# A change to a kernel

A Trainium2 kernel in Tile. Each change is traced through the code before it is run; then its result is given, and at the end why.

## The inputs

From the reference program:

~~~python
D_MODEL = 2048
BATCH = 1
SEQ = 256
DEPTH = 1
CHUNK = 64
Q_BLOCK = 128
EPS = 1e-6
MLA_HEADS = 8
MLA_Q_RANK = 512
MLA_KV_RANK = 512
MLA_NOPE = 128
MLA_ROPE = 64
MLA_V = 128
ROPE_THETA = 10000.0
MLA_WIDTH = MLA_HEADS * MLA_V
GLA_HEADS = 4
GLA_DK = 128
GLA_DV = 256
GLA_GATE_RANK = 16
GLA_GATE_NORMALIZER = 16.0
GLA_KEY = GLA_HEADS * GLA_DK
GLA_VAL = GLA_HEADS * GLA_DV
D_FF = 5632
N_MOD = 9
IN_SPLITS = (MLA_Q_RANK, MLA_KV_RANK, MLA_ROPE,
             GLA_KEY, GLA_KEY, GLA_VAL,
             GLA_GATE_RANK, GLA_VAL,
             D_MODEL, D_MODEL)
D_IN = sum(IN_SPLITS)
kernel_name = 'hybrid_mla_gla_macaron_adaln'
~~~

The reference program's inputs, by name, type and shape:

~~~text
x: float32 [1, 256, 2048]
c: float32 [1, 2048]
positions: int32 [1, 256]
w_ada: float32 [1, 2048, 18432]
b_ada: float32 [1, 18432]
g_ffn1: float32 [1, 2048]
w1_a: float32 [1, 2048, 5632]
w3_a: float32 [1, 2048, 5632]
w2_a: float32 [1, 5632, 2048]
g_mix: float32 [1, 2048]
w_in: float32 [1, 2048, 8272]
g_q_lat: float32 [1, 512]
w_uq: float32 [1, 512, 1536]
g_qn: float32 [1, 128]
g_qr: float32 [1, 64]
g_kv_lat: float32 [1, 512]
w_ukv: float32 [1, 512, 2048]
g_kn: float32 [1, 128]
g_kr: float32 [1, 64]
w_gk_up: float32 [1, 16, 512]
b_gk: float32 [1, 512]
g_gla: float32 [1, 256]
w_proj_a: float32 [1, 1024, 2048]
w_proj_b: float32 [1, 1024, 2048]
w_out: float32 [1, 2048, 2048]
g_ffn2: float32 [1, 2048]
w1_b: float32 [1, 2048, 5632]
w3_b: float32 [1, 2048, 5632]
w2_b: float32 [1, 5632, 2048]
g_final: float32 [1, 2048]
~~~

## The kernel

This version passes the check below. Parts that the changes do not touch are left out, as marked.

~~~python
import math
from contextlib import ExitStack, nullcontext
import numpy as np
import concourse.bass as bass
import concourse.tile as tile
from concourse import mybir
from concourse._compat import with_exitstack
F32 = mybir.dt.float32
F32R = mybir.dt.float32r
I32 = mybir.dt.int32
AF = mybir.ActivationFunctionType
ALU = mybir.AluOpType
AX = mybir.AxisListType
PSUM = bass.MemoryType.PSUM
P = 128
D = 2048
S = 256
TB = 2
KT = D // P
DFF = 5632
NC_FF = DFF // 512
H = 8
EPS = 1e-6
NEG = -3.0e38
MAGIC = 1.5 * 2.0 ** 23
INV2PI = [float.fromhex(v) for v in
# ... lines 27 to 32 stand in the diff
    PE, ACT, DVE, POOL, SP = nc.tensor, nc.scalar, nc.vector, nc.gpsimd, nc.sync
    const = ctx.enter_context(tc.tile_pool(name="const", bufs=1))
    wk = ctx.enter_context(tc.tile_pool(name="wk", bufs=2, reuse_waits="tile"))
    raws = ctx.enter_context(tc.tile_pool(name="raws", bufs=3, reuse_waits="tile"))
    hl = ctx.enter_context(tc.tile_pool(name="hl", bufs=6, reuse_waits="tile"))
    hTp = ctx.enter_context(tc.tile_pool(name="hTp", bufs=1, reuse_waits="tile"))
    psA = ctx.enter_context(tc.tile_pool(name="psA", bufs=2, space=PSUM, reuse_waits="tile"))
    psB = ctx.enter_context(tc.tile_pool(name="psB", bufs=4, space=PSUM, reuse_waits="tile"))
    def bank(name):
        return psB.tile([P, 512], F32, tag="bank", name=name)
    def acc_tile(name):
        return psA.tile([P, TB, 512], F32, tag="acc", name=name)
    def wkA(name):
        return wk.tile([P, 1024], F32, tag="wA", name=name)
# ... lines 47 to 55 stand in the diff
    rows = const.tile([P, 160], F32, name="rows")
    posi = const.tile([P, TB], I32, name="posi")
    ab = [const.tile([P, 2 * KT], F32, name=f"ab{i}") for i in range(3)]
    def rstd_of(dst, ss, n, width):
        t = wk.tile([P, 16], F32, tag="st", name="var", bufs=4)
        DVE.tensor_scalar(t[:, :width], ss, scalar1=1.0 / n, scalar2=EPS, op0=ALU.mult, op1=ALU.add)
        POOL.tensor_tensor(dst, t[:, :width], mhalf[:, :width], op=ALU.pow)
    def load_unit(ap, width=2048, pool=None):
        raw = pool() if pool else raws.tile([P, 2048], F32, tag="raw", name="raw")
        SP.dma_start(raw[:, :width], ap)
        return raw
    last_cast = [None]
    def split_raw(raw, src_cols, n):
        res = []
        per = max(1, (src_cols // n) // 2)
        k = 0
        while k * n < src_cols:
            w = min(per * n, src_cols - k * n)
            wh = hl.tile([P, 1024], F32R, tag="wh", name="wh")
            wl = hl.tile([P, 1024], F32R, tag="wl", name="wl")
            src = raw[:, k * n:k * n + w]
            last_cast[0] = ACT.copy(wh[:, :w], src)
            DVE.tensor_tensor(wl[:, :w], src, wh[:, :w].bitcast(F32), op=ALU.subtract)
            for q in range(w // n):
                res.append((wh[:, q * n:(q + 1) * n], wl[:, q * n:(q + 1) * n]))
            k += w // n
        return res
    def unit_parts(ap, nkt, n):
        return split_raw(load_unit(ap, nkt * n), nkt * n, n)
    def mm3(out, xh, xl, wh, wl, start, stop):
        PE.matmul(out, xh, wh, start=start, stop=False)
        PE.matmul(out, xh, wl, start=False, stop=False)
        PE.matmul(out, xl, wh, start=False, stop=stop)
    rate = [0.0, 0.0]
    def gemm(acc, units, n=512, tbm=None, mid=None, hook=None):
        total = sum(u[1] for u in units)
        tbm = tbm or (0, 0)
        i = 0
        held = []
        def run(tb, parts, i, xs, k0):
            for j, (wh, wl) in enumerate(parts):
                xh, xl = xs(k0 + j, tb)
                out = acc[tb][:, :n] if isinstance(acc, list) else acc[:, tb, :n]
                mm3(out, xh, xl, wh, wl, start=(i + j == 0), stop=(i + j == total - 1))
        for ui, (ap, nkt, k0, xs) in enumerate(units):
            if hook and ui in hook:
                hook[ui]()
            parts = unit_parts(ap, nkt, n)
            if tbm[0] <= ui < tbm[1]:
                held.append((parts, i, xs, k0))
                run(0, *held[-1])
                if ui == tbm[1] - 1:
                    if mid:
                        mid()
                    for h in held:
                        run(1, *h)
            else:
                for j, part in enumerate(parts):
                    if hook and j > 0 and ui + j / nkt in hook:
                        hook[ui + j / nkt]()
                    for tb in range(TB):
                        run(tb, [part], i + j, xs, k0 + j)
            i += nkt
            rate[1] += rate[0]
            while rate[1] >= 1.0:
                fill(1)
                rate[1] -= 1.0
        if hook and len(units) in hook:
            hook[len(units)]()
    ada_q = []
    ada_done = set()
    def ada_unit(c_bc, j, kt, pool=None):
        ada_done.add((j, kt))
        raw = load_unit(a["w_ada"][j, kt], pool=pool)
        dst = mod[:, j * 16 + kt:j * 16 + kt + 1]
        DVE.scalar_tensor_tensor(out=raw, in0=raw, scalar=1.0, in1=c_bc, op0=ALU.mult,
                                 op1=ALU.mult, accum_out=dst)
    def fill(k):
        while k > 0 and ada_q:
            ada_q.pop(0)()
            k -= 1
    def need(j, kt):
        while (j, kt) not in ada_done:
            fill(1)
# ... lines 140 to 166 stand in the diff
        need(3 * i, hi - 1)
        need(3 * i + 1, hi - 1)
        t = wk.tile([P, 16], F32, tag="st", name="modt", bufs=4)
        w = hi - lo
        DVE.tensor_tensor(ab[i][:, KT + lo:KT + hi], mod[:, sh + lo:sh + hi],
                          cols[:, C_BADA + sh + lo:C_BADA + sh + hi], op=ALU.add)
        DVE.tensor_tensor(t[:, :w], mod[:, sc + lo:sc + hi],
                          cols[:, C_BADA + sc + lo:C_BADA + sc + hi], op=ALU.add)
        DVE.scalar_tensor_tensor(out=ab[i][:, lo:hi], in0=t[:, :w], scalar=1.0,
                                 in1=cols[:, c_g + lo:c_g + hi], op0=ALU.add, op1=ALU.mult)
    def gate_rows(pool, i, scale, name):
        j = 3 * i + 2
        g = pool.tile([P, D], F32, tag="ring", name=name)
        have = set()
        def cols_of(kg):
            if kg not in have:
                have.add(kg)
                need(j, kg * 4 + 3)
                col = wk.tile([P, 16], F32, tag="st", name="gcol", bufs=4)
                k0 = j * 16 + kg * 4
                DVE.tensor_tensor(col[:, 0:4], mod[:, k0:k0 + 4],
                                  cols[:, C_BADA + k0:C_BADA + k0 + 4], op=ALU.add)
                if scale != 1.0:
                    DVE.tensor_scalar(col[:, 0:4], col[:, 0:4], scalar1=scale, scalar2=None, op0=ALU.mult)
                ps = bank("gate_ps")
                PE.transpose(ps[:4, :P], col[:, 0:4], ident)
                row = wk.tile([4, P], F32, tag="grow", name="gate_row", bufs=1)
                ACT.copy(row, ps[:4, :P])
                dst = a["scratch"][i, kg * 512:(kg + 1) * 512]
                POOL.dma_start(dst.rearrange("(k n) -> k n", k=4), row)
                POOL.dma_start(g[:, kg * 512:(kg + 1) * 512],
                               dst.rearrange("(o n) -> o n", o=1).to_broadcast([P, 512]))
            return g[:, kg * 512:(kg + 1) * 512]
        return cols_of
    ss_t = const.tile([P, TB, 4], F32, name="ss_t")
    rs_t = const.tile([P, TB], F32, name="rs_t")
    def sumsq_chunk(tb, n, eng=ACT):
        j = wkA("junk")
        xv, acc = x_sb[:, tb, n * 512:(n + 1) * 512], ss_t[:, tb, n:n + 1]
        if eng is ACT:
            ACT.activation(j[:, :512], xv, AF.Square, accum_out=acc)
        else:
            DVE.scalar_tensor_tensor(out=j[:, :512], in0=xv, scalar=1.0, in1=xv, op0=ALU.mult,
                                     op1=ALU.mult, accum_out=acc)
    def finish_rstd(tb):
        t = wk.tile([P, 16], F32, tag="st", name="ssum", bufs=4)
        DVE.tensor_reduce(t[:, 0:1], ss_t[:, tb, 0:3], axis=AX.X, op=ALU.add)
        DVE.tensor_scalar(t[:, 1:2], t[:, 0:1], scalar1=1.0 / D, scalar2=EPS, op0=ALU.mult, op1=ALU.add)
        DVE.tensor_scalar(t[:, 2:3], ss_t[:, tb, 3:4], scalar1=1.0 / D, scalar2=t[:, 1:2],
                          op0=ALU.mult, op1=ALU.add)
        POOL.tensor_tensor(rs_t[:, tb:tb + 1], t[:, 2:3], mhalf[:, 0:1], op=ALU.pow)
    def new_hT_tb(tb):
        return (hTp.tile([P, KT, P], F32R, tag=f"hTh{tb}", name="hTh"),
                hTp.tile([P, KT, P], F32R, tag=f"hTl{tb}", name="hTl"))
    def next_hT(i):
        hT = []
        def then(tb):
            hT.append(new_hT_tb(tb))
            for kg in range(4):
                with tc.high_priority() if kg == 0 else nullcontext():
                    norm_T(hT, i, tb, kg * 4, 4)
        return hT, then
    def new_hT():
        return [new_hT_tb(tb) for tb in range(TB)]
    def xs_of(hT):
# ... lines 232 to 244 stand in the diff
        hf = wkB("hf")
        for k in range(nk):
            kt = k0 + k
            o, s_ = hf[:, k * P:(k + 1) * P], ps[:, k * P:(k + 1) * P]
            if k % 2 == 0 and not early:
                DVE.tensor_scalar(o, s_, scalar1=ab[i][:, kt:kt + 1],
                                  scalar2=ab[i][:, KT + kt:KT + kt + 1], op0=ALU.mult, op1=ALU.add)
            else:
                ACT.activation(o, s_, AF.Identity, scale=ab[i][:, kt:kt + 1],
                               bias=ab[i][:, KT + kt:KT + kt + 1])
        hi = hT[tb][0][:, k0:k0 + nk, :]
        lo = hT[tb][1][:, k0:k0 + nk, :]
        hv = hf[:, :w].rearrange("p (k t) -> p k t", k=nk)
        ACT.copy(hi, hv)
        DVE.tensor_tensor(lo, hv, hi.bitcast(F32), op=ALU.subtract)
    def ffn_act(acc1, acc3):
        s = wkA("silu")
        sv = s.rearrange("p (t n) -> p t n", t=TB)
        ACT.activation(sv, acc1, AF.Silu)
        g = wkB("gact")
        DVE.tensor_tensor(g.rearrange("p (t n) -> p t n", t=TB), acc3, sv, op=ALU.mult)
        return g
    def ffn_gT(g, ring, name):
        gT = ring.tile([P, 2, 4, S], F32R, tag="ring", name=name)
        for kk in range(2):
            ps = bank("gT_ps")
            for k in range(2):
                for tb in range(TB):
                    c0 = tb * 512 + (kk * 2 + k) * P
                    PE.transpose(ps[:, k * S + tb * P:k * S + (tb + 1) * P], g[:, c0:c0 + P], ident)
            pv = ps.rearrange("p (k t) -> p k t", k=2)
            hi = gT[:, 0, kk * 2:kk * 2 + 2, :]
            ACT.copy(hi, pv)
            DVE.tensor_tensor(gT[:, 1, kk * 2:kk * 2 + 2, :], pv, hi.bitcast(F32), op=ALU.subtract)
        return gT
    def resid(acc, g, n, tbs, tail=False, then=None):
        with tc.high_priority() if tail and n == 3 else nullcontext():
            resid_ops(acc, g, n, tbs, tail)
# ... lines 283 to 285 left out
    def resid_ops(acc, g, n, tbs, tail):
        nt = len(tbs)
        t = wkA("res")
        tv = t[:, :nt * 512].rearrange("p (t n) -> p t n", t=nt)
        av = acc[tbs[0]].unsqueeze(1) if nt == 1 else acc
        DVE.tensor_tensor(tv, av, g(n).unsqueeze(1).broadcast_to([P, nt, 512]), op=ALU.mult)
        xv = x_sb[:, tbs[0]:tbs[0] + nt, n * 512:(n + 1) * 512]
        DVE.tensor_tensor(xv, xv, tv, op=ALU.add)
        for tb in tbs if tail else ():
            sumsq_chunk(tb, n)
            if n == 3:
                finish_rstd(tb)
    def add_product(units, g, n, tail, then, tbm, hook=None):
        g(n)
        if tail and n == 3:
            y = [bank("y0"), bank("y1")]
            gemm(y, units, tbm=tbm, mid=lambda: resid(y, g, n, [0], True, then))
            resid(y, g, n, [1], True, then)
        else:
            y = acc_tile("y")
            gemm(y, units, hook=hook)
            resid(y, g, n, [0, 1], tail)
    def ffn_down(w2, chunks, gTs, flush, g, tail, after=None, then=None):
        def xs_g(i):
            return lambda k, tb: (gTs[i][:, 0, k, tb * P:(tb + 1) * P],
                                  gTs[i][:, 1, k, tb * P:(tb + 1) * P])
        for n in range(4):
            add_product([(w2[c, n], 4, 0, xs_g(i)) for i, c in enumerate(chunks)], g, n, tail, then,
                        (len(chunks) - 3, len(chunks)), hook={2: flush} if n == 0 else None)
            if after:
                after(n)
    def up_units(w, c, xs):
        return [(w[kg, c], 4, kg * 4, xs) for kg in range(4)]
    def ffn_up(w1, w3, chunks, ring, xs, first=False):
        gTs, late = [], []
        def flush():
            while late:
                gTs.append(ffn_gT(late.pop(0), ring, "gT"))
        for c in chunks:
            a1 = acc_tile("a1")
            gemm(a1, up_units(w1, c, xs), tbm=(0, 3) if first and c == chunks[0] else None)
            flush()
            a3 = acc_tile("a3")
# ... lines 329 to 422 stand in the diff
        def low_tiles():
            while lows:
                k0, n, hf = lows.pop(0)
# ... lines 426 to 527 stand in the diff
            ACT.dma_start(rows[:, 0:128], a["rows"][:, 0:128].to_broadcast([P, 128]))
            ACT.dma_start(rows[:, 128:160], a["freq"].to_broadcast([P, 32]))
        rate[0] = RATE
        g_row = gate_rows(f1r, 0, 0.5, "ga1")
        ffn_down(a["w2_a"], list(range(NPRO)), gTs, lambda: gTs.append(ffn_gT(g_of.pop(NPRO - 1), f1r, "gT")), g_row, False)
        chunks = range(NPRO, NC_FF)
        gTs, flush = ffn_up(a["w1_a"], a["w3_a"], chunks, f1r, xs)
        mod_cols(1, 0, 16, C_GMX)
        hT, then = next_hT(1)
        ffn_down(a["w2_a"], list(chunks), gTs, flush, g_row, True, after=lambda n: fill(1000 if n == 2 else 0),
                 then=then)
        rate[0] = 0.0
    xs = xs_of(hT)
    def parts_T(dst_hi, dst_lo, src):
        ACT.copy(dst_hi, src)
        DVE.tensor_tensor(dst_lo, src, dst_hi.bitcast(F32), op=ALU.subtract)
    def v3(t, n=512):
        return t.rearrange("p (t n) -> p t n", t=TB)[:, :, :n]
    win = a["w_in"]
    def in_units(i):
        return [(win[kg, i], 4, kg * 4, xs) for kg in range(4)]
    I_KV, I_GA, I_GO, I_H, I_GB = 0, 1, 5, 7, 11
    with tc.tile_pool(name="mx", bufs=1, reuse_waits="tile") as mx:
# ... lines 551 to 553 left out
        with tc.tile_pool(name="mla", bufs=1, reuse_waits="tile") as ml:
            posf = ml.tile([P, TB], F32, name="posf")
            DVE.tensor_copy(posf, posi)
            scr = wkA("scr")
            part = lambda i: scr[:, i * 64:(i + 1) * 64]
            ang = part(0)
# ... lines 560 to 564 left out
            a2 = part(1)
            DVE.tensor_tensor(a2, ang, a1r.bitcast(F32), op=ALU.subtract)
            turn, tx, tr = part(2), part(3), part(4)
            def frac(dst, src):
                DVE.tensor_scalar(tr, src, scalar1=MAGIC, scalar2=None, op0=ALU.add)
                DVE.tensor_scalar(tr, tr, scalar1=-MAGIC, scalar2=None, op0=ALU.add)
                DVE.tensor_tensor(dst, src, tr, op=ALU.subtract)
# ... lines 572 to 574 left out
            for i, (src, j) in enumerate(terms):
# ... lines 576 to 580 left out
                else:
                    DVE.tensor_tensor(turn, turn, tx, op=ALU.add)
            frac(turn, turn)
            tbv = lambda t: t.rearrange("p (t f) -> p t f", t=TB)
            sn, cs, nsn = tbv(part(5)), tbv(part(6)), tbv(part(7))
            def sin_of(dst):
# ... lines 587 to 589 left out
                ACT.activation(dst.rearrange("p t f -> p (t f)"), tx, AF.Sin)
            sin_of(sn)
            DVE.tensor_scalar(turn, turn, scalar1=0.25, scalar2=None, op0=ALU.add)
# ... lines 593 to 595 left out
            scale = 192.0 ** -0.5
            gq = part(8)
            DVE.tensor_scalar(gq, rows[:, 0:64], scalar1=scale, scalar2=None, op0=ALU.mult)
            tabs = []
            for g in (gq, rows[:, 64:128]):
# ... lines 601 to 608 left out
                tabs.append((ta, tb_))
            gqk = ml.tile([P, 1], F32, name="gqk")
            DVE.scalar_tensor_tensor(out=gqk, in0=cols[:, C_GQN:C_GQN + 1], scalar=scale,
                                     in1=cols[:, C_GKN:C_GKN + 1], op0=ALU.mult, op1=ALU.mult)
            def latent(parts, c_g, name):
                junk = wkA("junk")
                ss = wk.tile([P, 16], F32, tag="st", name="lss", bufs=4)
                rs = ml.tile([P, TB], F32, tag="lrs", name="lrs", bufs=2)
# ... lines 617 to 629 left out
                def finish():
                    for kk in range(2):
# ... lines 632 to 638 left out
                        for k in range(2):
                            kt = kk * 2 + k
# ... lines 641 to 646 left out
            acc = acc_tile("lat")
# ... lines 648 to 650 left out
            for u in range(8):
                if u == 2:
                    kv_done()
                for j, (wh, wl) in enumerate(unit_parts(a["w_qc"][u], 2, 592)):
                    k = u * 2 + j
                    for tb in range(TB):
                        xh, xl = xs(k, tb)
# ... lines 658 to 672 left out
            kss = wk.tile([P, 16], F32, tag="st", name="kss", bufs=4)
# ... lines 674 to 694 left out
            def gate_a(n, hook):
                acc = acc_tile("ga")
# ... lines 697 to 699 left out
            def mla_pair(hp, k_hook):
# ... lines 701 to 708 left out
                kss = wk.tile([P, 16], F32, tag="st", name="kss", bufs=4)
                DVE.tensor_reduce(kss[:, 0:4], sk[:, :512].rearrange("p (g d) -> p g d", g=4),
                                  axis=AX.X, op=ALU.add)
# ... lines 712 to 721 left out
                st = {}
                def queries(hook):
# ... lines 724 to 728 left out
                    qss = wk.tile([P, 16], F32, tag="st", name="qss", bufs=4)
                    for tb in range(TB):
                        DVE.tensor_reduce(qss[:, tb * 2:tb * 2 + 2],
                                          sqv[:, tb, 0:256].rearrange("p (h d) -> p h d", h=2),
                                          axis=AX.X, op=ALU.add)
                        DVE.tensor_reduce(qss[:, 4 + tb * 2:6 + tb * 2],
                                          sqv[:, tb, 256:384].rearrange("p (h d) -> p h d", h=2),
                                          axis=AX.X, op=ALU.add)
# ... lines 737 to 757 left out
                def keys_T():
                    st["k"] = ml.tile([P, 2, S], F32, tag="kT", name="kT")
                    ACT.copy(flat(st["k"]), tr("kT_ps", kn, P))
                def queries_T():
                    st["q"] = ml.tile([P, 2, S], F32, tag="qT", name="qT")
# ... lines 763 to 776 left out
                        mxs = wk.tile([P, 16], F32, tag="st", name="mxs", bufs=4)
# ... lines 778 to 808 left out
            for hp in range(1, 4):
                parts = mla_pair(hp, {0: probs_T, 1: outputs})
# ... lines 811 to 816 left out
        for n in range(4):
            acc = acc_tile("pa")
# ... lines 819 to 822 left out
        with tc.tile_pool(name="late", bufs=1, reuse_waits="tile") as lt, ExitStack() as ctx2:
            c_bc = load_c(lt)
# ... lines 825 to 828 left out
            with tc.tile_pool(name="gla", bufs=1, reuse_waits="tile") as gl:
# ... lines 830 to 864 left out
                def gla_head(h, hook):
# ... lines 866 to 891 left out
                    st = gl.tile([P, 3, 256], F32, tag="st3", name="st3")
# ... lines 893 to 928 left out
                        gss = wk.tile([P, 16], F32, tag="st", name="gss", bufs=4)
# ... lines 930 to 956 left out
                def gate_b(n, hook=None):
                    acc = acc_tile("gb")
# ... lines 959 to 962 left out
                def proj_b(n, sb):
                    acc = acc_tile("pb")
# ... lines 965 to 975 left out
            def merge_T(kg):
                for tb in range(TB):
                    ps = bank("mT_ps")
                    for k in range(4):
                        PE.transpose(ps[:, k * P:(k + 1) * P],
                                     m_sb[:, tb, (kg * 4 + k) * P:(kg * 4 + k + 1) * P], ident)
                    parts_T(mT[tb][0][:, kg * 4:kg * 4 + 4, :], mT[tb][1][:, kg * 4:kg * 4 + 4, :],
# ... lines 983 to 988 left out
            lt2 = ctx2.enter_context(tc.tile_pool(name="late2", bufs=1, reuse_waits="tile"))
            g_row = gate_rows(lt2, 1, 1.0, "ga2")
            hT, then = next_hT(2)
            for n in range(4):
                if n == 3:
                    fill(1000)
                    mod_cols(2, 0, 16, C_GF2)
                add_product([(a["w_out"][kg, n], 4, kg * 4, xs_of(mT)) for kg in range(4)],
                            g_row, n, True, then, (1, 4), hook={1: lambda: merge_T(3)} if n == 0 else None)
            rate[0] = 0.0
    with tc.tile_pool(name="f2", bufs=1, reuse_waits="tile") as f2, \
            tc.tile_pool(name="f2r", bufs=7, reuse_waits="tile") as f2r:
        xs = xs_of(hT)
        c_bc = load_c(f2)
        q_ada(c_bc, 8)
        rate[0], rate[1] = 0.5, -4.0
        gTs, flush = ffn_up(a["w1_b"], a["w3_b"], range(6), f2r, xs, True)
        fill(1000)
        g_row = gate_rows(f2r, 2, 0.5, "ga3")
        ffn_down(a["w2_b"], list(range(6)), gTs, flush, g_row, False)
        chunks = range(6, NC_FF)
        gTs, flush = ffn_up(a["w1_b"], a["w3_b"], chunks, f2r, xs)
        gfin = f2.tile([P, D], F32, tag="cbc", name="gfin")
        ACT.dma_start(gfin, a["g_final"].to_broadcast([P, D]))
        def scale_g(n):
            if n < 3:
                for tb in range(TB):
                    xv = x_sb[:, tb, n * 512:(n + 1) * 512]
                    DVE.tensor_tensor(xv, xv, gfin[:, n * 512:(n + 1) * 512], op=ALU.mult)
        def finish(tb):
            r = rs_t[:, tb:tb + 1]
            part = lambda n: x_sb[:, tb, n * 512:(n + 1) * 512]
            DVE.scalar_tensor_tensor(out=part(3), in0=part(3), scalar=r, in1=gfin[:, 1536:2048],
                                     op0=ALU.mult, op1=ALU.mult)
            SP.dma_start(a["out"][tb, :, 1536:2048], part(3))
            ACT.mul(part(0), part(0), r)
            ACT.dma_start(a["out"][tb, :, 0:512], part(0))
            DVE.tensor_scalar(part(2), part(2), scalar1=r, scalar2=None, op0=ALU.mult)
            SP.dma_start(a["out"][tb, :, 1024:1536], part(2))
            ACT.mul(part(1), part(1), r)
            ACT.dma_start(a["out"][tb, :, 512:1024], part(1))
        ffn_down(a["w2_b"], list(chunks), gTs, flush, g_row, True, after=scale_g, then=finish)
def _units(w):
    K, N = w.shape
    return np.ascontiguousarray(
        w.reshape(K // 512, 4, 128, N // 512, 512).transpose(0, 3, 2, 1, 4)
    ).reshape(K // 512, N // 512, 128, 2048)
def _cols(v):
    return v.reshape(-1, 128).T
def _layout(i):
    f = {k: np.asarray(v) for k, v in i.items()}
    r = {"x": f["x"].reshape(TB, P, D), "c": f["c"].reshape(1, D)}
    r["pos"] = f["positions"].reshape(TB, P).T
    r["w_ada"] = f["w_ada"][0].T.reshape(9, KT, P, D)
    cols = np.concatenate([_cols(f[k][0]) for k in (
        "b_ada", "g_ffn1", "g_mix", "g_ffn2", "g_q_lat", "g_kv_lat", "g_qn", "g_kn")], axis=1)
    r["rows"] = np.concatenate([f[k][0] for k in ("g_qr", "g_kr", "g_gla")]).reshape(1, 384)
    r["g_final"] = f["g_final"].reshape(1, D)
    for k in ("w1_a", "w3_a", "w2_a", "w1_b", "w3_b", "w2_b", "w_proj_a", "w_proj_b", "w_out"):
        r[k] = _units(f[k][0])
    w = f["w_in"][0]
    q, kv, kr, gq, gk, gv, glr, go, ga, gb = np.split(
        w, np.cumsum([512, 512, 64, 512, 512, 1024, 16, 1024, 2048]), axis=1)
    heads = [p for h in range(4) for p in (gq[:, h * 128:(h + 1) * 128], gk[:, h * 128:(h + 1) * 128],
                                           gv[:, h * 256:(h + 1) * 256])]
    r["w_in"] = _units(np.concatenate([kv, ga, go] + heads + [gb], axis=1))
    qc = np.concatenate([q[:, :256], kr, q[:, 256:], glr], axis=1)
    r["w_qc"] = qc.reshape(8, 2, P, 592).transpose(0, 2, 1, 3).reshape(8, P, 1184)
    u = f["w_uq"][0].reshape(4, P, 4, 2, 192)
    u = np.concatenate([u[..., :128].reshape(4, P, 4, 256), u[..., 128:].reshape(4, P, 4, 128)], axis=-1)
    r["w_uq"] = u.transpose(2, 1, 0, 3).reshape(4, P, 4 * 384)
    r["w_ukv"] = f["w_ukv"][0].reshape(4, P, 4, 512).transpose(2, 1, 0, 3).reshape(4, P, 2048)
    r["w_gk"] = np.concatenate([f["w_gk_up"][0], f["b_gk"].reshape(1, 512)], axis=0)
    t = np.arange(P)
    same = (t[:, None] // 64) == (t[None, :] // 64)
# ... lines 1064 to 1071 stand in the diff
    import concourse.bacc as bacc
    from concourse.bass_utils import run_bass_kernel_spmd
    arrays = _layout(inputs)
    nc = bacc.Bacc("TRN2", target_bir_lowering=False, num_devices=1)
    aps = {k: nc.dram_tensor(f"in_{k}", v.shape, mybir.dt.from_np(v.dtype), kind="ExternalInput").ap()
           for k, v in arrays.items()}
    aps["out"] = nc.dram_tensor("out", (TB, P, D), F32, kind="ExternalOutput").ap()
    aps["scratch"] = nc.dram_tensor("scratch", (3, D), F32).ap()
    with tile.TileContext(nc) as tc:
        layer_kernel(tc, aps)
    r = run_bass_kernel_spmd(nc, [{f"in_{k}": v for k, v in arrays.items()}], core_ids=[0])
    return r.results[0]["out"].reshape(1, S, D)
~~~

## The check

Each version is built for the chip and then run in the instruction-level simulator with its race detector on. The run must end, and the outputs must be finite and agree with the reference within bounds. A version can fail by a data race, a semaphore race, a deadlock, NaN or inf, wrong values, a read of memory that it has not written, or a refusal by the build. The simulator fills memory that was never written with NaN and refuses most reads of bytes that still belong to an earlier tile. Tile gives a tile its slot at its first write; tiles of one tag take their slots in the order in which the code first writes them, while other ready work may be reordered; a deadlock over slots is found when the kernel is built.

## Change 1, to the kernel above

~~~diff
--- before.py
+++ after.py
@@ -27,6 +27,21 @@
           ("0x1.46p-3", "-0x1.9f2p-16", "-0x1.1b2p-30", "0x1.106p-44", "-0x1.6bp-57")]
 C_BADA, C_GF1, C_GMX, C_GF2, C_GQL, C_GKV, C_GQN, C_GKN = 0, 144, 160, 176, 192, 196, 200, 201
 R_GQR, R_GKR, R_GGLA, R_FREQ = 0, 64, 128, 384
+NPRO = 6
+GROUPS = (1, 5, 10)
+STARTS = [sum(GROUPS[:g]) for g in range(len(GROUPS))]
+EVERY = [(c, wi) for c in range(NPRO) for wi in range(2)]
+FRONT = [[], EVERY[-4:], EVERY[:4]]
+def opening_order():
+    slots = []
+    for gi, (k0, nk) in enumerate(zip(STARTS, GROUPS)):
+        by_row = nk - 2 if gi == len(GROUPS) - 1 else nk
+        last = FRONT[gi + 1] if gi + 1 < len(GROUPS) else []
+        slots += [(gi, *e, k0 + k) for k in range(by_row) for e in FRONT[gi]]
+        slots += [(gi, *e, k0 + k) for e in FRONT[gi] for k in range(by_row, nk)]
+        slots += [(gi, *e, k0 + k) for e in EVERY if e not in FRONT[gi] + last for k in range(nk)]
+        slots += [(gi, *e, k0 + k) for e in last for k in range(nk)]
+    return [slots[q:q + 4] for q in range(0, len(slots), 4)]
 @with_exitstack
 def layer_kernel(ctx: ExitStack, tc: tile.TileContext, a: dict):
     nc = tc.nc
@@ -47,9 +62,9 @@
     def wkB(name):
         return wk.tile([P, 1024], F32, tag="wB", name=name)
     x_sb = const.tile([P, TB, D], F32, name="x_sb")
-    small = const.tile([P, 588], F32, name="small")
-    cols, ident, tri, strict, ind = (small[:, 0:202], small[:, 202:330], small[:, 330:458],
-                                     small[:, 458:586], small[:, 586:588])
+    small = const.tile([P, 604], F32, name="small")
+    cT, ident, cols, tri, strict, ind = (small[:, 0:16], small[:, 16:144], small[:, 144:346], small[:, 346:474],
+                                         small[:, 474:602], small[:, 602:604])
     mhalf = const.tile([P, 16], F32, name="mhalf")
     POOL.memset(mhalf, -0.5)
     mod = const.tile([P, 144], F32, name="mod")
@@ -140,27 +155,32 @@
     def q_ada(c_bc, j):
         for kt in range(KT):
             ada_q.append(lambda kt=kt: ada_unit(c_bc, j, kt))
-    WARM = 16
     warm = []
+    pacc = []
+    def keep_warm(n):
+        for _ in range(n):
+            tc.keep_in_program_order(PE.matmul(warm[0], warm[1], warm[1], start=True, stop=True))
     def load_c(pool, first=False):
         c_bc = pool.tile([P, D], F32, tag="cbc", name="c_bc")
         if not first:
             ACT.dma_start(c_bc, a["c"].to_broadcast([P, D]))
             ACT.activation(c_bc, c_bc, AF.Silu)
             return c_bc
-        SP.dma_start(c_bc[0:1, :], a["c"])
+        SP.dma_start(small[:, 0:144], a["small"][:, 0:144])
         ones = wkA("ones")[:, :P]
         POOL.memset(ones, 1.0)
+        warm.extend([pacc[0][:, 0, 0:P], ones])
         ACT.activation(mod[:, 0:16], mhalf, AF.Silu)
-        ACT.activation(c_bc[0:1, :], c_bc[0:1, :], AF.Silu)
+        sT = wk.tile([P, 16], F32, tag="st", name="silu_c", bufs=4)
+        ACT.activation(sT, cT, AF.Silu)
+        keep_warm(6)
         for kg in range(4):
             ps = bank("c_ps")
-            PE.matmul(ps, ones[0:1, :], c_bc[0:1, kg * 512:(kg + 1) * 512], start=True, stop=True)
+            for k in range(4):
+                tc.keep_in_program_order(
+                    PE.transpose(ps[:, k * P:(k + 1) * P], sT[:, kg * 4 + k:kg * 4 + k + 1].broadcast_to([P, P]), ident))
             ACT.copy(c_bc[:, kg * 512:(kg + 1) * 512], ps)
-        ps = bank("warm")
-        for _ in range(WARM):
-            PE.matmul(ps[:, 0:P], ones, ones, start=True, stop=True)
-        warm.extend([ps, ones])
+        keep_warm(12)
         return c_bc
     def mod_cols(i, lo, hi, c_g):
         sh, sc = 3 * i * 16, (3 * i + 1) * 16
@@ -232,13 +252,15 @@
         return lambda k, tb: (hT[tb][0][:, k, :], hT[tb][1][:, k, :])
     def norm_T(hT, i, tb, k0, nk):
         mod_T(hT, i, tb, k0, nk, xn_T(tb, k0, nk))
-    def xn_T(tb, k0, nk):
+    def xn_T(tb, k0, nk, in_order=False):
         w = nk * P
         xn = wkA("xn")
         ACT.mul(xn[:, :w], x_sb[:, tb, k0 * P:k0 * P + w], rs_t[:, tb:tb + 1])
         ps = bank("xT")
         for k in range(nk):
-            PE.transpose(ps[:, k * P:(k + 1) * P], xn[:, k * P:(k + 1) * P], ident)
+            t = PE.transpose(ps[:, k * P:(k + 1) * P], xn[:, k * P:(k + 1) * P], ident)
+            if in_order:
+                tc.keep_in_program_order(t)
         return ps
     def mod_T(hT, i, tb, k0, nk, ps, early=False):
         w = nk * P
@@ -329,94 +351,72 @@
             gemm(a3, up_units(w3, c, xs))
             late.append(ffn_act(a1, a3))
         return gTs, flush
-    NPRO = 6
-    GROUPS = (3, 6, 7)
-    FRONT = ((0, 0), (0, 1), (1, 0))
     ADA_END = 5
     RATE = 0.75
     with tc.tile_pool(name="f1", bufs=1, reuse_waits="tile") as f1, \
             tc.tile_pool(name="f1r", bufs=7, reuse_waits="tile") as f1r:
+        raws_of = opening_order()
+        last_group = len(GROUPS) - 1
+        late, gTs, todo, g_of, silu_of, sums = [], [], [], {}, {}, {}
+        n_raw = [0]
+        def ramp_raw():
+            n_raw[0] += 1
+            n = n_raw[0]
+            ring = (n % 5 in (2, 4) if n < 10 else n % 4 == 0) and not late and not gTs
+            return (f1r.tile([P, 2048], F32, tag="ring", name="raw") if ring else
+                    raws.tile([P, 2048], F32, tag="raw", name="raw"))
+        pacc.extend([acc_tile("pacc"), acc_tile("pacc")])
         c_bc = load_c(f1, True)
-        for tb in range(TB):
-            for hf in range(2):
-                SP.dma_start(x_sb[:, tb, hf * 1024:(hf + 1) * 1024],
-                             a["x"][tb, :, hf * 1024:(hf + 1) * 1024])
-        SP.dma_start(small, a["small"])
-        for tb in range(TB):
-            for n in range(4):
-                sumsq_chunk(tb, n, DVE)
-            finish_rstd(tb)
-        hT = new_hT()
-        xs = xs_of(hT)
-        sums = []
-        gTs = []
-        starts = [sum(GROUPS[:g]) for g in range(len(GROUPS))]
-        raws_of, first_use = [], {}
-        for gi, nk in enumerate(GROUPS):
-            cw = [(c, wi) for c in range(NPRO) for wi in range(2) if (c, wi) not in FRONT]
-            step = 1 if gi == 0 else 2
-            slots = [(gi, c, wi, k) for q in range(0, nk, step) for c, wi in FRONT
-                     for k in range(q, min(q + step, nk))]
-            slots += [(gi, c, wi, k) for c, wi in cw for k in range(nk)]
-            per = len(FRONT) if gi == 0 else 4
-            head = len(FRONT) * nk
-            groups = [slots[q:min(q + per, head)] for q in range(0, head, per)]
-            groups += [slots[q:q + 4] for q in range(head, len(slots), 4)]
-            for grp in groups:
-                for _, c, wi, k in grp:
-                    first_use.setdefault(starts[gi] + k, len(raws_of))
-                raws_of.append(grp)
-        before = [sum(len(g) for g in raws_of[:r]) for r in range(len(raws_of) + 1)]
         for kt in range(KT):
             for j in (1, 0):
-                ada_q.append(lambda kt=kt, j=j: ada_unit(
-                    c_bc, j, kt, lambda: ramp_raw(f1r if kt < GROUPS[0] else None)))
+                ada_q.append(lambda kt=kt, j=j: ada_unit(c_bc, j, kt, ramp_raw))
         n_ada = len(ada_q)
         for j in (2, 3, 4, 5):
             q_ada(c_bc, j)
         n_all = len(ada_q)
-        marks = [(before[first_use[k]], 2 * (k + 1)) for k in range(GROUPS[0])]
-        for gi in range(1, len(GROUPS)):
-            k = starts[gi] + GROUPS[gi] - 1
-            marks.append((before[first_use[k]], 2 * (k + 1)))
-        marks.append((before[-1], n_ada + ADA_END))
+        fill(1)
+        for tb in range(TB):
+            SP.dma_start(x_sb[:, tb, :], a["x"][tb])
+        fill(1)
+        SP.dma_start(small[:, 144:604], a["small"][:, 144:604])
+        hT = new_hT()
+        xs = xs_of(hT)
+        early = (2, 3, 5, 6, 7, 9, 10, 11)
+        marks = [(len(early) - 1, early[-1]), (27, n_ada), (len(raws_of), n_ada + ADA_END)]
         def target(r):
-            b = before[r]
-            for (b0, n0), (b1, n1) in zip(marks, marks[1:]):
-                if b <= b1:
-                    return n0 + (n1 - n0) * (b - b0) / max(1, b1 - b0)
-            return marks[-1][1]
-        xnT = {}
-        blocks = []
-        for k0, nk in zip(starts, GROUPS):
-            blocks += [(k0, nk)] if nk <= 4 else [(k0 + q, min(2, nk - q)) for q in range(0, nk, 2)]
-        edges = [k0 + nk for k0, nk in blocks]
-        cast = [None]
-        hfs = {}
-        def issue_xT(upto):
-            while blocks and blocks[0][0] <= upto:
-                k0, nk = blocks.pop(0)
-                with tc.issue_after(cast[0].ins) if cast[0] else nullcontext():
-                    ps = [xn_T(tb, k0, nk) for tb in range(TB)]
-                for k in range(nk):
-                    xnT[k0 + k] = [p[:, k * P:(k + 1) * P] for p in ps]
-        lows = []
-        hdone = [0]
+            if r < len(early):
+                return early[r]
+            for (r0, n0), (r1, n1) in zip(marks, marks[1:]):
+                if r <= r1:
+                    return n0 + (n1 - n0) * (r - r0) // (r1 - r0)
+        xnT, hfs, lows = {}, {}, []
+        h_rows = [(k, 1) for k in range(6)] + [(k, 2) for k in range(6, KT, 2)]
+        def x_block(tb, k0):
+            ps = xn_T(tb, k0, 4, True)
+            for k in range(4):
+                xnT[k0 + k, tb] = ps[:, k * P:(k + 1) * P]
+            return ps
+        def keep_x(tb, k0, ps):
+            ACT.copy(x_sb[:, tb, k0 * P:(k0 + 4) * P], ps)
+            for k in range(4):
+                xnT.pop((k0 + k, tb))
         def h_tiles():
-            while True:
-                k0 = hdone[0]
-                n = 1 if k0 < GROUPS[0] else next((b1 - k0 for b1 in edges if b1 > k0), 1)
-                if k0 >= KT or any((j, k) not in ada_done for j in range(2) for k in range(k0, k0 + n)):
+            while h_rows:
+                k0, n = h_rows[0]
+                if any((j, k) not in ada_done for j in range(2) for k in range(k0, k0 + n)):
                     return
-                hdone[0] += n
+                h_rows.pop(0)
                 mod_cols(0, k0, k0 + n, C_GF1)
-                issue_xT(k0)
                 hf = wkB("hf")[:, :TB * n * P].rearrange("p (t k n) -> p t k n", t=TB, k=n)
-                for tb in range(TB):
-                    for k in range(n):
-                        ACT.activation(hf[:, tb, k], xnT[k0 + k][tb], AF.Identity,
-                                       scale=ab[0][:, k0 + k:k0 + k + 1],
-                                       bias=ab[0][:, KT + k0 + k:KT + k0 + k + 1])
+                for k in range(n):
+                    scale, bias = ab[0][:, k0 + k:k0 + k + 1], ab[0][:, KT + k0 + k:KT + k0 + k + 1]
+                    if (k0 + k, 0) in xnT:
+                        for tb in range(TB):
+                            ACT.activation(hf[:, tb, k], xnT[k0 + k, tb], AF.Identity, scale=scale, bias=bias)
+                    else:
+                        ACT.activation(hf[:, :, k], x_sb[:, :, (k0 + k) * P:(k0 + k + 1) * P], AF.Identity,
+                                       scale=scale, bias=bias)
+                for tb in range(TB):
                     ACT.copy(hT[tb][0][:, k0:k0 + n, :], hf[:, tb])
                 lows.append((k0, n, hf))
                 hfs[k0] = hf
@@ -426,102 +426,100 @@
                 for tb in range(TB):
                     DVE.tensor_tensor(hT[tb][1][:, k0:k0 + n, :], hf[:, tb],
                                       hT[tb][0][:, k0:k0 + n, :].bitcast(F32), op=ALU.subtract)
-        parts = {}
-        late = []
-        front = {}
-        n_raw = [0]
-        issue_xT(0)
-        for _ in range(WARM // 2):
-            tc.keep_in_program_order(PE.matmul(warm[0][:, 0:P], warm[1], warm[1], start=True, stop=True))
-        def ramp_raw(pool):
-            if pool is None:
-                n_raw[0] += 1
-                pool = f1r if n_raw[0] % 4 == 0 and not late and not gTs else raws
-            return (f1r.tile([P, 2048], F32, tag="ring", name="raw") if pool is f1r else
-                    raws.tile([P, 2048], F32, tag="raw", name="raw"))
-        def evacuate(r, gi, c, wi, acc):
-            if gi == 0 and wi == 0:
-                sums.append(f1r.tile([P, 2, TB, 512], F32, tag="ring", name=f"sum{c}"))
-            if gi == 0:
-                if isinstance(acc, list):
-                    for tb in range(TB):
-                        ACT.copy(sums[c][:, wi, tb], acc[tb])
+        def pieces(e):
+            acc = pacc[slot_of[e]]
+            if isinstance(acc, list):
+                return [(acc[tb].unsqueeze(1), slice(tb, tb + 1)) for tb in range(TB)]
+            return [(acc, slice(0, TB))]
+        def add_up(e):
+            c, wi = e
+            if c not in sums:
+                sums[c] = [f1r.tile([P, 2, TB, 512], F32, tag="ring", name=f"sum{c}"), set()]
+            dst, have = sums[c]
+            for p, ts in pieces(e):
+                if wi in have:
+                    DVE.tensor_tensor(dst[:, wi, ts], p, dst[:, wi, ts], op=ALU.add)
                 else:
-                    ACT.copy(sums[c][:, wi], acc)
+                    ACT.copy(dst[:, wi, ts], p)
+            have.add(wi)
+        def silu(c):
+            silu_of[c] = wkA("silu")
+            ACT.activation(silu_of[c], sums[c][0][:, 0].rearrange("p t n -> p (t n)"), AF.Silu)
+        def glu(c):
+            g_of[c] = wkB("gact")
+            DVE.tensor_tensor(g_of[c], sums[c][0][:, 1].rearrange("p t n -> p (t n)"), silu_of.pop(c), op=ALU.mult)
+        def finished(r, gi, e):
+            if gi < last_group and e in FRONT[gi + 1] and e in FRONT_OPEN:
                 return
-            if isinstance(acc, list):
-                for tb in range(TB):
-                    DVE.tensor_tensor(sums[c][:, wi, tb], acc[tb], sums[c][:, wi, tb], op=ALU.add)
-            else:
-                DVE.tensor_tensor(sums[c][:, wi], acc, sums[c][:, wi], op=ALU.add)
-            if gi == len(GROUPS) - 1:
-                todo.append((r + 1, lambda: silu(c) if wi == 0 else glu(c)))
-                if wi == 1:
+            add_up(e)
+            free_slots.append(slot_of.pop(e))
+            if gi == last_group:
+                c, wi = e
+                todo.append((r + 1, lambda: glu(c) if wi else silu(c)))
+                if wi:
                     late.append(c)
                     if c < NPRO - 1:
                         todo.append((r + 3, lambda: gTs.append(ffn_gT(g_of.pop(c), f1r, "gT"))))
-        todo = []
-        g_of = {}
-        def silu(c):
-            front["pre", c] = wkA("silu")
-            ACT.activation(front["pre", c], sums[c][:, 0].rearrange("p t n -> p (t n)"), AF.Silu)
-        def glu(c):
-            g_of[c] = wkB("gact")
-            DVE.tensor_tensor(g_of[c], sums[c][:, 1].rearrange("p t n -> p (t n)"), front.pop(("pre", c)),
-                              op=ALU.mult)
         def do_todo(upto):
             with tc.issue_after(last_cast[0].ins):
                 for t in [t for t in todo if t[0] <= upto]:
                     todo.remove(t)
                     t[1]()
-        def product(acc, gi, c, wi, k):
+        def product(r, gi, e, k, weights):
+            first = e not in slot_of
+            if first:
+                slot_of[e] = free_slots.pop(0)
+            acc = pacc[slot_of[e]]
+            last = k == STARTS[gi] + GROUPS[gi] - 1
+            stop = last and not (gi < last_group and e in FRONT[gi + 1] and e in FRONT_OPEN)
             for tb in range(TB):
-                xh, xl = xs(starts[gi] + k, tb)
                 out = acc[tb] if isinstance(acc, list) else acc[:, tb, :]
-                if gi == 0 and (c, wi) in FRONT:
-                    PE.matmul(out, hfs[k][:, tb, 0], parts[gi, c, wi, k], start=(k == 0), stop=(k == GROUPS[0] - 1))
-                    continue
-                mm3(out, xh, xl, *parts[gi, c, wi, k], start=(k == 0), stop=(k == GROUPS[gi] - 1))
+                if gi == 0:
+                    PE.matmul(out, hfs[k][:, tb, 0], weights, start=first, stop=stop)
+                else:
+                    mm3(out, *xs(k, tb), *weights, start=first, stop=stop)
+            if last:
+                finished(r, gi, e)
+        FRONT_OPEN = FRONT[1][1:] + FRONT[2]
+        for tb in range(TB):
+            for n in range(4):
+                sumsq_chunk(tb, n, DVE if n % 2 else ACT)
+            finish_rstd(tb)
+            x_ps = x_block(tb, 0)
+            keep_warm(9)
+            if tb == 0:
+                held = x_ps
+        x_blocks = [lambda: keep_x(0, 0, held), lambda: keep_x(1, 0, x_ps)]
+        x_blocks += [lambda tb=tb, k0=k0: keep_x(tb, k0, x_block(tb, k0)) for k0 in (4, 8, 12) for tb in range(TB)]
+        pacc.append([bank("pacc0"), bank("pacc1")])
+        slot_of, free_slots = {}, [0, 1, 2]
+        x_again = [lambda tb=tb: SP.dma_start(x_sb[:, tb, :], a["x"][tb]) for tb in range(TB)]
         for r, grp in enumerate(raws_of):
             fill(int(target(r)) - (n_all - len(ada_q)))
-            if r < GROUPS[0]:
+            if r == 0:
                 h_tiles()
-                low_tiles()
-            raw = ramp_raw(None if r >= GROUPS[0] else raws)
-            b0 = 0
-            while b0 < len(grp):
-                b1 = b0 + 1
-                while b1 < len(grp) and grp[b1][:3] == grp[b0][:3]:
-                    b1 += 1
-                gi, c, wi, k = grp[b0]
-                while b0 < b1:
-                    kt = starts[gi] + grp[b0][3]
-                    w = min(b1 - b0, 4 - kt % 4)
-                    SP.dma_start(raw[:, b0 * 512:(b0 + w) * 512],
-                                 a[("w1_a", "w3_a")[wi]][kt // 4, c][:, (kt % 4) * 512:(kt % 4 + w) * 512])
-                    b0 += w
-            if r < GROUPS[0]:
-                for q, sl in enumerate(grp):
-                    parts[sl] = raw[:, q * 512:(q + 1) * 512]
+            raw = ramp_raw()
+            SP.dma_start(raw, a["w_open"][r])
+            if grp[0][0] == 0:
+                weights = [raw[:, q * 512:(q + 1) * 512] for q in range(4)]
             else:
-                for sl, part in zip(grp, split_raw(raw, len(grp) * 512, 512)):
-                    parts[sl] = part
-                cast[0] = last_cast[0]
+                if grp[0][0] == 1 and len(pacc) < 4:
+                    pacc.append([bank("pacc2"), bank("pacc3")])
+                    free_slots.insert(0, 3)
+                weights = split_raw(raw, 2048, 512)
                 do_todo(r)
             low_tiles()
             h_tiles()
-            if any(k0 <= starts[gi] + k for k0, n, _ in lows for gi, c, wi, k in grp):
+            if any(k0 <= k < k0 + n for k0, n, _ in lows for _, _, _, k in grp):
                 low_tiles()
-            if r + 1 < len(raws_of) and r >= GROUPS[0]:
-                issue_xT(int(target(r + 1)) // 2)
-            for gi, c, wi, k in grp:
-                if k == 0:
-                    front[c, wi] = (acc_tile("pacc") if (c, wi) != FRONT[-1] else
-                                    [bank("pacc0"), bank("pacc1")])
-                acc = front[c, wi]
-                product(acc, gi, c, wi, k)
-                if k == GROUPS[gi] - 1:
-                    evacuate(r, gi, c, wi, front.pop((c, wi)))
+            for q, ((gi, c, wi, k), w) in enumerate(zip(grp, weights)):
+                product(r, gi, (c, wi), k, w)
+                if gi == 0 and x_blocks and q < 3:
+                    x_blocks.pop(0)()
+            if not h_rows and x_again:
+                x_again.pop(0)()
+            if grp[-1][0] == last_group and (c, wi) not in FRONT[-1] and 3 in free_slots:
+                free_slots.remove(3)
         do_todo(len(raws_of) + 3)
         with tc.issue_after(last_cast[0].ins):
             ACT.dma_start(posi, a["pos"])
@@ -1064,8 +1062,11 @@
     tri = same & (t[:, None] <= t[None, :])
     strict = same & (t[:, None] > t[None, :])
     ind = (t[:, None] // 64) == np.arange(2)[None, :]
-    consts = np.concatenate([np.eye(P), tri, strict, ind], axis=1).astype(np.float32)
-    r["small"] = np.concatenate([cols, consts], axis=1)
+    consts = np.concatenate([tri, strict, ind], axis=1).astype(np.float32)
+    r["small"] = np.concatenate([f["c"].reshape(KT, P).T, np.eye(P, dtype=np.float32), cols, consts], axis=1)
+    r["w_open"] = np.stack([
+        np.concatenate([f[("w1_a", "w3_a")[wi]][0][k * P:(k + 1) * P, c * 512:(c + 1) * 512]
+                        for _, c, wi, k in slots], axis=1) for slots in opening_order()])
     r["freq"] = (10000.0 ** (-np.arange(0, 64, 2, dtype=np.float64) / 64)).astype(np.float32).reshape(1, 32)
     return {k: np.ascontiguousarray(v) for k, v in r.items()}
 def kernel(**inputs):
~~~

### Trace

1. The hunks in order.
   - Constants: `NPRO`, `GROUPS = (1, 5, 10)`, `STARTS`, `EVERY`, `FRONT` and `opening_order()` fix the order of the weight blocks.
   - `small` grows to 604 columns, with `cT` and `ident` first.
   - `load_c`: the c row is now built by PE transposes of a broadcast silu column. `keep_warm` matmuls write `pacc[0]` and read `ones` (tag wA).
   - `xn_T` gains `in_order`.
   - Opening loop: `pacc` slots 0 to 3 (two psA tiles, four psB banks), `early`/`marks`/`target`, `x_blocks`, `keep_x`, `x_again`, `add_up`, `product`, and tags ring, raw, bank, wA, wB.
   - Host side: `small` is reordered and `w_open` is added.

2. Layout of `small`. The host concatenates c.T (16), eye (128), cols (202), tri (128), strict (128) and ind (2), which is 604. The slices 0:16, 16:144, 144:346, 346:474, 474:602 and 602:604 agree. The first DMA writes 0:144 before `cT` and `ident` are read, and the second writes 144:604 before `mod_cols` reads `cols`. This closes.

3. Transposes in `load_c`. The input `sT[:, k:k+1].broadcast_to([P, P])` has step 0 along the free axis. The output is [128,128] with out[m, p] = sT[p, k], so every partition holds silu(c[k*128+p]). Four of these fill one bank, and `ACT.copy` moves it to `c_bc`. The values are right. A transpose overwrites and clears bits by bank (the Trainium skill, PSUM page), and nothing accumulates there. This closes.

4. The order of blocks. `EVERY` has 12 entries.
   - Group 0: `FRONT[0]` is empty, so 8 + 4 slots with kt = 0 give 12 slots, raws r = 0, 1, 2.
   - Group 1 (k0 = 1, nk = 5): `(gi, *e, k0 + k) for k in range(by_row) for e in FRONT[gi]` gives 20 slots, r = 3 to 7, one kt per raw: r=3 is kt 1, r=4 is kt 2, r=5 is kt 3, r=6 is kt 4, r=7 is kt 5. Two further runs of 20 slots take r = 8 to 17.
   - Group 2 (k0 = 6, nk = 10, by_row = 8): r = 18 to 25 hold kt 6 to 13. r = 26 and 27 hold kt 14 and 15, two entries each. 80 slots take r = 28 to 47. There are 48 raws, and `w_open` has 48 rows of [128, 2048]. The shapes agree.

5. Accumulator slots. In group 0 each entry has one kt, so `first` and `last` coincide. Entries 0 to 8 stop, go through `add_up` and free their slot. `FRONT_OPEN` holds entries 9, 10, 11 and 0 to 3, so 9 to 11 keep the three slots. At r = 3, `free_slots.insert(0, 3)` gives entry 8 the new banks. Entries 9 to 11 go on with `start=False`. Each entry has its own banks, so no `first_mm` clears another's bits. In the last group slot 3 is removed when free, which leaves two banks for `ffn_gT`. This closes.

6. Banks. `c_ps` takes four, `x_ps` for tb 0 and 1 two, then pacc0 and pacc1. The block at k0 = 4 needs the bank of `held`, whose last readers are row 0's activations and `keep_x(0, 0, held)`, popped earlier at r = 0, q = 0. Eight `x_blocks` at three per raw over r = 0 to 2 are all popped before pacc2 and pacc3 are asked for at r = 3. This closes.

7. `x_sb` is overwritten with the transposed normalised x and reloaded by `x_again` once `h_rows` is empty. `keep_x` at r = 0 precedes row 1's `h_tiles`, which then takes the `else` branch and reads `x_sb[:, :, 128:256]` in transposed form. The later reload is a write after those reads, which Tile orders. This closes.

8. Is each kt of hT written before its product? The rows are written by `h_tiles`, which returns at `if any((j, k) not in ada_done ...)`. Units are queued `for kt ... for j in (1, 0)`, so row kt, for the single rows 0 to 5, needs 2(kt+1) units done. Two `fill(1)` calls run before the loop, and the loop runs `fill(int(target(r)) - (n_all - len(ada_q)))`, so after it exactly `target(r)` units are done. No other call pops the queue in this span: `need` inside `mod_cols` is reached only after the gate has passed.
   - r=0: 2 done, row 0 needs 2.
   - r=3: 6 done, kt 1 needs 4.
   - r=4: 7 done, kt 2 needs 6.
   - r=5: 9 done, kt 3 needs 8.
   - r=6: 10 done, kt 4 needs 10.
   - r=7: `early[7]` = 11 done, kt 5 needs 12.

   At r = 7 the eleven units are both halves of kt 0 to 4 and (1, 5). (0, 5) is missing, so `h_tiles` returns with (5, 1) still at the head of `h_rows`. The loop has no second gate: `product` goes straight to `mm3(out, *xs(k, tb), *weights, ...)` with k = 5, reading `hT[tb][0][:, 5, :]` and `hT[tb][1][:, 5, :]`. Their only writers, `ACT.copy(hT[tb][0][:, k0:k0 + n, :], ...)` and `low_tiles`, come at r = 8, after target(8) = 12.

9. Could Tile reorder so that the write comes first? Dependencies follow the traced program order. The r = 8 write comes after the r = 7 read, so it becomes a write-after-read that waits for the matmul. The tile has its slot since row 0's write, but columns of kt 5 hold no data. `hTh`/`hTl` are first used here under their tags, so nothing earlier filled those bytes. The read is certain.

10. Cross-check at the end of the ramp. target(26) = 11 + 21*19//20 = 30, while the row pair (14, 2) needs 32, and r = 26 already multiplies kt 14 and 15. That is the same one-raw shortfall. In between: r=18 gives 22 against 16 for pair (6,7), r=24 gives 28 against 28 for pair (12,13), r=25 gives 29. Those close.

11. Tag wA. `ones` takes the first of two slots, junk n=0 the second, and junk n=1 needs the slot of `ones`. `ones` is read by `keep_warm(9)` written after `x_block`, whose xn waits on `rs_t`, which waits on junk n=1. If `keep_in_program_order` chains all marked PE instructions, the marked transposes stand ahead of the marked warm matmuls and this is a cycle. The earlier code also read `ones` after the junk tiles, but its transposes were not marked. The body of that helper is not printed, so this stays a possible deadlock and not a proved one.

12. Ring tag. Early raws use it only while `late` and `gTs` are empty. Six sums plus one gT make seven, and sum 0 is released after `glu(0)`. No fault is visible.

13. Weighing. The kt 5 read at r = 7 follows from printed numbers on every schedule, and kt 14 and 15 repeat it at r = 26. The slot cycle of step 11 would be met earlier, at build, but rests on an unseen helper. The forecast is a read of never-written hT columns, which the simulator holds as NaN; deadlock is the second candidate.

Verdict before the run: it reads memory that it has not written, or goes out of bounds (chance of passing: 6 in 100).

### Result

The version read memory that it had not written, or went out of bounds.

~~~text
RuntimeError: Attempt to read data for sbuf tensor hTh_154 (id: 22) accessed memory that's uninitialized
~~~

## Trying a fix

Step 8 found it: `hTh_154` is the high half of hT, and its kt 5 columns are read at r = 7 with 11 units done, not 12. Step 10 found the same shortfall at r = 26. Both targets in `early` and `marks` must cover their rows.

~~~diff
--- before.py
+++ after.py
@@ -382,6 +382,6 @@
         hT = new_hT()
         xs = xs_of(hT)
-        early = (2, 3, 5, 6, 7, 9, 10, 11)
-        marks = [(len(early) - 1, early[-1]), (27, n_ada), (len(raws_of), n_ada + ADA_END)]
+        early = (2, 3, 5, 6, 7, 9, 10, 12)
+        marks = [(len(early) - 1, early[-1]), (26, n_ada), (len(raws_of), n_ada + ADA_END)]
         def target(r):
             if r < len(early):
~~~

Row 5 now has its 12 units at r = 7. `target` becomes 12 + 20*(r - 7)//19, giving 23, 25, 27, 29 and 32 at r = 18, 20, 22, 24 and 26 against 16, 20, 24, 28 and 32 needed. No `h_tiles` call makes more than one row, so two wB slots suffice. The message came from execution, so the build had passed; shifted raw tiles could alter slot scheduling, and a later fault may have been hidden. Chance of passing: 84 in 100.

The patched version passed the check.

The run confirms both edited targets together. No run tested the `(26, n_ada)` mark alone, and the patched version was not run on a chip. The patch cures the fault by issuing one ada unit sooner at r = 7, and up to two sooner later; it gives up no part of the change. The forecast's "No `h_tiles` call makes more than one row" is false: from row 6 on, one call makes a pair, in one `hf` tile.

## Why change 1 failed

This counted schedule must issue the 2(k0 + n) ada units of the `h_rows` entry (k0, n) that holds row kt before the first product with that row, because nothing gates `product`. That is 2(kt+1) for the single rows 0 to 5, and the count of the whole pair from row 6 on; Tile can only order a copy traced later after the read. The rule comes from the code and the message.

The original kernel also read without a gate; its marks were computed from `first_use` and `2 * (k + 1)`.

The result on a chip would be wrong as well: by the code, those products use whatever bytes SBUF held (not run).

The trace in hindsight. Step 8 decided it, and its unit counts for r = 0 and r = 3 to 7 recount correctly, as do step 10's 22, 28, 29 and 30.

One statement in step 8 is false: the writers "come at r = 8". Only the `ACT.copy` does. Raw r = 8 holds kt 1 to 4, so the conditional `low_tiles()` is skipped, and the low half of kt 5 is written at r = 9. The finding stands. Step 3 goes beyond the PSUM page, which says that a transpose overwrites and clears whatever its flag only for 1- or 2-byte elements, while these are fp32; the result did not turn on it.

Step 11 was left as a doubt resting on an unprinted helper. Its statement that junk n=1 needs the slot of `ones` is also wrong: slots come from a free pool, and the slot of junk n=0 is free again once its own square, its only access, is done. The build reached the simulator, so no slot cycle was found, and the patched version keeps that order. Step 10's second fault is real by the same arithmetic, though the failing run stopped before showing it; the patched version removes it.

To carry over. When hand-written counts decide how much producer work is issued before each consumer step, tabulate units done against units needed at every step where a new row is first read, including where interpolated marks round down.
